# A change to a kernel

A Trainium2 kernel in raw Bass. Each change is traced through the code before it is run; then its result is given, and at the end why.

## The inputs

From the reference program:

~~~python
D_MODEL = 1024
BATCH = 1
SEQ = 128
DEPTH = 2
DEC_BATCH = 1
DEC_SEQ = 512
PAST_LEN = 128
GRID_W = 64
MIX_W = D_MODEL
N_HEADS = 4
QK_DIM = 64
V_DIM = 2 * QK_DIM
ATTN_W = N_HEADS * V_DIM
F_GROUPS = 4
F_CH = (MIX_W - ATTN_W) // F_GROUPS
FOURIER_W = F_GROUPS * F_CH
QK_W = N_HEADS * 2 * QK_DIM
IN_W = 2 * QK_W + ATTN_W + FOURIER_W
ROPE_THETA = 10000.0
Q_BLOCK = 128
D_FF = 2816
N_EXPERTS = 8
TOP_K = 2
D_FF_E = 1024
N_DENSE = (DEPTH + 1) // 2
N_MOE = DEPTH // 2
N_MOD = 6
EPS = 1e-6
kernel_name = "hybrid_diffattn_fnet_prefix_dit_step"
_drawn_inputs = setup_inputs
def setup_inputs(seed: int = 0) -> dict:
    key = jax.random.key(seed)
    ks = jax.random.split(key, 24)
    D = D_MODEL
    def nrm(k, shape, s):
        return jax.random.normal(k, shape, jnp.float32) * s
    return {
        "x_prompt": nrm(ks[0], (BATCH, SEQ, D), 1.0),
        "x_sample": nrm(ks[1], (DEC_BATCH, DEC_SEQ, D), 1.0),
        "cache_k": nrm(ks[2], (DEC_BATCH, DEPTH, PAST_LEN, N_HEADS, 2, QK_DIM), 1.0),
        "cache_v": nrm(ks[3], (DEC_BATCH, DEPTH, PAST_LEN, N_HEADS, V_DIM), 1.0),
        "c": nrm(ks[4], (DEC_BATCH, D), 1.0),
        "c_ctx": nrm(ks[5], (D,), 1.0),
        "g_attn_pre": 1.0 + nrm(ks[6], (DEPTH, D), 0.05),
        "g_attn_post": 1.0 + nrm(ks[7], (DEPTH, D), 0.05),
        "g_ffn_pre": 1.0 + nrm(ks[8], (DEPTH, D), 0.05),
        "g_ffn_post": 1.0 + nrm(ks[9], (DEPTH, D), 0.05),
        "w_ada": nrm(ks[10], (DEPTH, D, N_MOD * D), 0.5 * D ** -0.5),
        "b_ada": nrm(ks[11], (DEPTH, N_MOD * D), 0.01),
        "w_in": nrm(ks[12], (DEPTH, D, IN_W), D ** -0.5),
        "lam_params": nrm(ks[13], (DEPTH, 4, QK_DIM), 0.1),
        "g_subln": 1.0 + nrm(ks[14], (DEPTH, V_DIM), 0.05),
        "w_fnet": nrm(ks[15], (DEPTH, F_GROUPS, F_CH, F_CH), F_CH ** -0.5),
        "w_out": nrm(ks[16], (DEPTH, MIX_W, D), MIX_W ** -0.5),
        "w_gate": nrm(ks[17], (N_DENSE, D, D_FF), D ** -0.5),
        "w_up": nrm(ks[18], (N_DENSE, D, D_FF), D ** -0.5),
        "w_down": nrm(ks[19], (N_DENSE, D_FF, D), D_FF ** -0.5),
        "w_router": nrm(ks[20], (N_MOE, D, N_EXPERTS), D ** -0.5),
        "e_gate": nrm(ks[21], (N_MOE, N_EXPERTS, D, D_FF_E), D ** -0.5),
        "e_up": nrm(ks[22], (N_MOE, N_EXPERTS, D, D_FF_E), D ** -0.5),
        "e_down": nrm(ks[23], (N_MOE, N_EXPERTS, D_FF_E, D), D_FF_E ** -0.5),
    }
def setup_inputs(seed=0):
    import zlib
    import numpy as np
    out = dict(_drawn_inputs(seed))
    spreads = {}
    factors = {}
    for name, (base, spread) in spreads.items():
        noise = np.random.default_rng([zlib.crc32(name.encode()), seed]).standard_normal(out[name].shape)
        drawn = base * np.exp(spread * noise) if base else spread * noise
        out[name] = __import__('jax').numpy.asarray(drawn.astype(out[name].dtype))
    for name, factor in factors.items():
        out[name] = (out[name] * factor).astype(out[name].dtype)
    return out
~~~

## The kernel

This version passes the check below. Parts that the changes do not touch are left out, as marked.

~~~python
import math
from contextlib import ExitStack
import numpy as np
import concourse.bass as bass
from concourse import mybir
from concourse.alu_op_type import AluOpType as ALU
F32 = mybir.dt.float32
F32R = mybir.dt.float32r
U32 = mybir.dt.uint32
I32 = mybir.dt.int32
ACT = mybir.ActivationFunctionType
AX = mybir.AxisListType
D = 1024
KC = D // 128
L = 2
T_LAT, T_CTX, PAST = 512, 128, 128
T = T_LAT + T_CTX
NT = T // 128
H, QK, V = 4, 64, 128
G = 4
F_DENSE, F_EXP, E = 2816, 1024, 8
UNIT = 2048
RING = 3
FIRST = 8
# ... lines 25 to 36 left out
BANK = 512
# ... lines 38 to 57 left out
def stat_no(l, kind, t=0):
    if kind == "pre_a" and l == 0:
        return t + 1
    if kind == "sub":
        return l * 21 + 6
    base = {"post_a": 6 + 21 * l, "pre_f": 6 + 21 * l, "post_f": 16 + 21 * l, "pre_a": 16}[kind]
    if kind == "post_f" and l == L - 1:
        return base + t + 1
    if kind[:4] == "post":
        return base + max(2 * t - 1, 0) + 1
    return base + min(2 * t + 2, 2 * NT - 1) + 1
def stat_col(l, kind, t=0):
    return l * 40 + {"pre_a": 0, "sub": 20, "post_a": 5, "pre_f": 10, "post_f": 15}[kind] + t
# ... lines 71 to 76 left out
        self.i, self.per, self.at = i, per, list(self.total)
# ... lines 78 to 85 left out
        before, k = self.total[b], self.per.get(b, 0) if self.i is not None else 0
# ... lines 87 to 89 left out
def build(nc, dram, out):
# ... lines 91 to 93 left out
    with ExitStack() as ctx:
        def sem(name):
            return ctx.enter_context(nc.semaphore(name))
        top = [(nc.sbuf_base + 31) // 32 * 32]
        def at(name, shape, dt, offset):
            return nc.alloc_sbuf_tensor_at(name, shape, dt, offset=offset)
# ... lines 100 to 109 left out
        act_off = top[0]
        hn_h = sb("hn_h", [128, KC, T], F32R)
        hn_l = sb("hn_l", [128, KC, T], F32R)
        half_kc = KC // 2 * T * 4
        mx_h = at("mx_h", [128, KC, T], F32R, act_off)
        mx_l = at("mx_l", [128, KC, T], F32R, act_off + 2 * half_kc)
        junk = at("junk", [128, NT, D], F32, act_off)
        o_all = at("o_all", [128, NT, H * V], F32, act_off + half_kc)
        probs = at("probs", [128, 2, 2, T], F32, act_off + 3 * half_kc)
        o_sq = at("o_sq", [128, NT, H * V], F32, act_off + 3 * half_kc)
        eacc = at("eacc", [128, NT, D], F32, act_off)
        xg = at("xg", [128, KC, 2, SLOTS], F32R, act_off + 20480)
        y_l = [at("y_l0", [128, D], F32R, act_off + 36864), at("y_l1", [128, D], F32R, x_off + 14336)]
# ... lines 123 to 125 left out
        m_off = top[0]
        top[0] += 51200
        fT = at("fT", [128, G, T], F32, m_off)
        qT = at("qT", [128, H, T], F32, m_off + 10240)
        kT = at("kT", [128, H, T + PAST], F32, m_off + 20480)
        vt = at("vt", [128, NT + 1, H * V], F32, m_off + 32768)
        rope_t = at("rope_t", [128, T_LAT], F32, m_off + 45056)
# ... lines 133 to 139 stand in the diff
        hid_l = at("hid_l", [128, 2, T], F32R, m_off + 10240)
        acc = at("acc", [128, NT, D], F32, m_off + 25600)
        z = at("z", [128, NT, D], F32, m_off + 25600)
        ht_h = at("ht_h", [128, NT, D], F32R, m_off)
        ht_l = at("ht_l", [128, NT, D], F32R, m_off + 20480)
        junk2 = at("junk2", [128, NT, D], F32, m_off)
        pick = at("pick", [128, NT, SLOTS], F32R, m_off + 40960)
        pickT = at("pickT", [128, 2, T], F32R, m_off + 46080)
        gate_off = top[0]
        gate_bc = sb("gate_bc", [128, 2, D])
        w_fn = at("w_fn", [128, G * 128], F32, gate_off)
        m12 = at("m12", [128, G, 2, 128], F32, gate_off + 2048)
# ... lines 152 to 154 left out
        ident, rot, c128, s128 = (consts[:, 128 * i:128 * (i + 1)] for i in range(4))
# ... lines 156 to 169 left out
        ssq = sb("ssq", [128, L * 40])
        msq = sb("msq", [128, L * 40])
        rstd = sb("rstd", [128, L * 40])
# ... lines 173 to 177 left out
        gsub = sb("gsub", [128, L])
# ... lines 179 to 215 left out
        ps = ctx.enter_context(nc.psum_tensor("ps", [128, 8 * BANK], F32))
        def bank(b, lo, hi):
            return ps[:, b * BANK + lo:b * BANK + hi]
# ... lines 219 to 224 left out
        bank_full = [sem(f"bank_full{b}") for b in range(8)]
        bank_free = [sem(f"bank_free{b}") for b in range(8)]
        params_landed, x_landed = sem("params_landed"), sem("x_landed")
# ... lines 228 to 233 left out
        ssq_ready, rstd_ready = sem("ssq_ready"), sem("rstd_ready")
# ... lines 235 to 239 left out
        o_ready = sem("o_ready")
        sub_v_ready, sub_h_ready, mxa_ready = sem("sub_v_ready"), sem("sub_h_ready"), sem("mxa_ready")
        m12_ready = sem("m12_ready")
        zh_ready, zl_ready = sem("zh_ready"), sem("zl_ready")
# ... lines 244 to 260 left out
        fills = Fills()
# ... lines 262 to 269 left out
        def _(pe):
            mm = nc.tensor.matmul
            def fill(key, b):
                before = fills.next(key, b)
                if not (isinstance(before, int) and before == 0):
                    pe.wait_ge(bank_free[b], before)
            def all_read():
                for b in range(8):
                    if fills.total[b]:
                        pe.wait_ge(bank_free[b], fills.total[b])
# ... lines 280 to 350 left out
            def proj_in(l):
# ... lines 352 to 367 left out
                for u in range(6, 8):
                    n = unit_no["in", l, u]
                    pe.wait_ge(wl_ready, n + 1)
                    for t in range(NT):
# ... lines 372 to 378 left out
                        last.then_inc(bank_full[b], 1)
                all_read()
            def attention(l):
# ... lines 382 to 386 left out
                def turn_probs(s):
# ... lines 388 to 393 left out
                    last.then_inc(bank_full[4], 1)
                def values(s):
# ... lines 396 to 402 left out
                    last.then_inc(bank_full[6], 1)
                for s, (h, t) in enumerate(steps):
                    pe.wait_ge(rope_ready, 2 * H * l + 2 * h + 2)
# ... lines 406 to 415 left out
                    last.then_inc(bank_full[0], 1)
# ... lines 417 to 426 left out
                    if s and ADA_STEPS[l][t] == 0:
                        values(s - 1)
                if turn is not None:
                    ada_turn(turn)
                turn_probs(len(steps) - 1)
# ... lines 432 to 441 stand in the diff
                        b = 2 + (2 * t + g2) % 6
                        fill(("z", l, t, g2), b)
                        for g in (2 * g2, 2 * g2 + 1):
# ... lines 445 to 461 stand in the diff
                    for g in range(G):
# ... lines 463 to 468 stand in the diff
                                          start=(i == 0 and t == 0 and j == 0), stop=(i == 1 and t == 3 and j == 2),
                                          skip_group_check=True)
                        if i == 1:
# ... lines 472 to 477 stand in the diff
                        for j, (zz, w) in enumerate(((z_h, dft_h), (z_h, dft_l), (z_l, dft_h))):
# ... lines 479 to 485 stand in the diff
                    for hf in range(2):
                        b = 4 + 2 * cond + hf
                        fill(("gate_bc", g, cond, hf), b)
                        for c in range(4):
                            last = mm(bank(b, c * 128, (c + 1) * 128), gcol[:, 4 * hf + c, cond:cond + 1].broadcast_to([128, 128]),
                                      ident, start=True, stop=True)
# ... lines 492 to 509 stand in the diff
                            if kh == 1:
                                last.then_inc(bank_full[b], 1)
                            elif t == NT - 1:
                                last.then_inc(sums_used, 1)
            def hidden(l, key, n0, i, slots, k):
                for part, name in enumerate(("gate", "up")):
# ... lines 516 to 518 left out
                    for j in range(2):
                        b = 2 * j
                        fill((key, name, j), b)
                        three([bank(b, 0, HALF), bank(b + 1, 0, HALF)],
                              lambda w, kk, j=j: w[:, kk * COLS + j * 128:kk * COLS + j * 128 + 128],
                              [(0, HALF), (HALF, T)], slots[part], range(KC)).then_inc(bank_full[b], 1)
            def down(l, key, n, i, slot, k):
                pe.wait_ge(wl_ready, n + 1 + i * k)
                pe.wait_ge(hid_ready, 2 + (i * 2 if k else 2 * (N_BLK - 1)))
                for t in range(NT):
                    for hf in range(2):
# ... lines 530 to 537 left out
                        last.then_inc(bank_full[b], 1)
# ... lines 539 to 550 left out
            def gather(key, chunks):
                for c in chunks:
# ... lines 553 to 558 left out
                    last.then_inc(bank_full[b], 1)
            def experts():
# ... lines 561 to 585 left out
                def turn(i, tiles):
                    pe.wait_ge(xg_act, 4 + i * 4)
                    pe.wait_ge(xg_dve, 4 + i * 4)
                    for j, (kind, q) in enumerate(EXP_UNITS):
# ... lines 590 to 622 left out
                        if j == 1:
                            for st, b in ((0, 2), (1, 3)):
# ... lines 625 to 628 left out
                                last.then_inc(bank_full[b], 1)
# ... lines 630 to 633 left out
                            last.then_inc(bank_full[4], 1)
# ... lines 635 to 639 left out
                            last.then_inc(bank_full[5], 1)
# ... lines 641 to 646 left out
                    for r in range(2 * NT):
# ... lines 648 to 654 left out
                        last.then_inc(bank_full[r % 4], 1)
                pe.wait_ge(trips_ready, 1)
                trips = pe.value_load(trips_i[0:1, 0:1], min_val=E, max_val=ROUNDS * E)
                with pe.Fori(0, trips) as i:
# ... lines 659 to 663 left out
                    with pe.Else():
                        fills.total = list(before)
                        turn(i, 1)
                    fills.leave(1)
            pe.wait_ge(params_landed, 80)
            pe.wait_ge(pool_const, 2)
            fill(("lam",), 0)
            pe.wait_ge(lam_v, 1)
            mm(bank(0, 0, 2 * L), ones[0:64, :], lam2[:, :, :].rearrange("p l a -> p (l a)"),
               start=True, stop=True).then_inc(bank_full[0], 1)
            pe.wait_ge(cond_ready, 1)
            pe.wait_ge(dft_ready, 1)
            for u in range(FIRST):
                ada(u, 6 + u % 2)
                if u:
                    ada_turn(u - 1, 5)
            ada_turn(FIRST - 1, 5)
# ... lines 681 to 686 stand in the diff
                first = first_products(unit_no["gate", 0, 0], [(("first", 0), "gate", j) for j in range(2)])
                turn_norm(l, "pre_f", first if l == 0 else router_products)
                (dense, experts)[l]()
        def full(eng, key, i=0, back=0):
            b, first, k = fills.named[key]
            first -= back * k
            eng.wait_ge(bank_full[b], first + i * k if k else first)
# ... lines 694 to 710 left out
        def free(ins, key):
            ins.then_inc(bank_free[fills.named[key][0]], 1)
        @block.sync
        def _(sp):
            sp.dma_start(consts[:, :], dram["consts"]).then_inc(params_landed, 16)
            sp.dma_start(vcol[:, :, :], dram["vcol"]).then_inc(params_landed, 16)
            sp.dma_start(lamt[:, :, :], dram["lam"]).then_inc(params_landed, 16)
            sp.dma_start(w_rt[:, :, :], dram["w_router"]).then_inc(params_landed, 16)
            sp.dma_start(w_fn[:, :], dram["w_fnet"][0]).then_inc(params_landed, 16)
            def unit(n, i=0, k=0, slot=None):
# ... lines 721 to 725 left out
                src = dram["stream"][n] if not k else dram["stream"][bass.ds(n + i * k, 1)].rearrange("a p n -> p (a n)")
                sp.dma_start(raw[s][:, :], src).then_inc(raw_landed[s], 16)
            def expert(e, turn):
                for j in range(N_EU):
                    m = N_STATIC + j
# ... lines 731 to 737 stand in the diff
            for l in range(L):
                first = unit_no["in", l, 0]
                while n < first + RING + 1:
                    unit(n)
                    n += 1
                multiplied(sp, first)
                sp.dma_start(kT[:, :, T_LAT:T], dram["cache_k"][l]).then_inc(cache_landed, 16)
                sp.dma_start(vt[:, NT, :], dram["cache_v"][l]).then_inc(cache_landed, 16)
                ready = unit_no["in", l, 7] + 1
                while n < ready + RING:
                    unit(n)
                    n += 1
                sp.wait_ge(k_out, H * (l + 1))
                sp.wait_ge(v_out, 2 * NT * (l + 1))
                sp.dma_start(out["new_k"][l], kT[:, :, T:T + T_CTX]).then_inc(stored, 16)
                sp.dma_start(out["new_v"][l], vt[:, 4, :]).then_inc(stored, 16)
                if l == 1:
                    sp.wait_ge(x_ready, 2 * NT)
                    sp.dma_start(w_fn[:, :], dram["w_fnet"][1]).then_inc(params_landed, 16)
# ... lines 757 to 790 left out
        def _(pool):
# ... lines 792 to 795 left out
            def split(n, i=0, k=0, count=1):
                s = n % RING
                pool.wait_ge(wh_ready, n + 1 + i * k)
                nc.gpsimd.tensor_tensor(wl[s][:, :], raw[s][:, :], wh[s][:, :].bitcast(F32), ALU.subtract).then_inc(wl_ready, count)
            def rsqrt(l, kind, width, no, count=1):
                c = stat_col(l, kind, no)
                pool.wait_ge(ssq_ready, stat_no(l, kind, no))
                nc.gpsimd.tensor_scalar(msq[:, c:c + count], ssq[:, c:c + count], 1.0 / width, EPS, ALU.mult, ALU.add).then_inc(pool_step, 1)
                steps[0] += 1
                pool.wait_ge(pool_step, steps[0])
                nc.gpsimd.tensor_tensor(rstd[:, c:c + count], msq[:, c:c + count], mhalf[:, 0:count], ALU.pow).then_inc(rstd_ready, 1)
# ... lines 807 to 813 left out
            def upto(n1):
                nonlocal n
                while n < n1:
                    split(n)
                    n += 1
            for l in range(L):
                if l == 0:
# ... lines 821 to 827 stand in the diff
                upto(unit_no["cos", l, 0] + 2)
                rsqrt(l, "sub", V, 0, 20)
                upto(min(unit_no["gate", l, 0] + 1, N_STATIC))
                two_norms((l, "post_a"), (l, "pre_f"))
                if l == 0:
# ... lines 833 to 861 left out
        def _(act):
            chain = [0]
            def split(n, i=0, k=0):
# ... lines 865 to 868 left out
                nc.scalar.copy(wh[s][:, :], raw[s][:, :]).then_inc(wh_ready, 1)
            def square(l, kind, src, t, to):
                c = stat_col(l, kind, t)
                nc.scalar.activation(to[:, t, :], src[:, t, :], ACT.Square, accum_out=ssq[:, c:c + 1]).then_inc(ssq_ready, 1)
            def normalise(l, kind, t):
                act.wait_ge(rstd_ready, stat_no(l, kind, t))
                c = stat_col(l, kind, t)
                nc.scalar.activation(z[:, t, :], x[:, t, :], ACT.Copy, scale=rstd[:, c:c + 1]).then_inc(z_ready, 1)
# ... lines 877 to 914 left out
            nc.scalar.copy(dft_h[:, :], consts[:, 256:512]).then_inc(act_const, 1)
            nc.scalar.copy(rt_h[:, :, :], w_rt[:, :, :]).then_inc(act_const, 1)
# ... lines 917 to 926 left out
            for l in range(L):
                n_in = unit_no["in", l, 0]
                norm_high(l, "pre_a")
                for u in range(6):
                    ahead(n_in + u)
                    for j in range(2):
                        c = 2 * u + j
                        if c < 4:
                            full(act, ("in", l, c))
                            nc.scalar.copy(qT[:, c, :].rearrange("p (a n) -> p a n", a=2), pair(2 * (c % 4))).then_inc(q_out, 1)
                            act.wait_ge(q_out, H * l + c + 1)
                            act.nop().then_inc(bank_free[2 * (c % 4)], 1)
                        if c >= 8:
                            full(act, ("in", l, c))
                            nc.scalar.copy(fT[:, c - 8, :].rearrange("p (a n) -> p a n", a=2), pair(2 * (c % 4))).then_inc(f_out, 1)
                            act.wait_ge(f_out, G * l + c - 8 + 1)
                            act.nop().then_inc(bank_free[2 * (c % 4)], 1)
# ... lines 944 to 946 left out
                def turned(s):
                    full(act, ("aT", l, s))
                    w = T if s % NT < 4 else 128
                    nc.scalar.copy(aT[:, s % 2, 0:w], bank(4, 0, w)).then_inc(aT_ready, 1)
                    act.wait_ge(aT_ready, 20 * l + s + 1)
                    act.nop().then_inc(bank_free[4], 1)
                for s in range(H * NT):
# ... lines 954 to 957 left out
                    for m in range(2):
                        src = pair(2 * m) if t < 4 else bank(2 * m, 0, T_CTX)
                        dst = probs[:, s % 2, m, 0:T].rearrange("p (a n) -> p a n", a=2) if t < 4 else probs[:, s % 2, m, 0:T_CTX]
# ... lines 961 to 965 left out
                    act.nop().then_inc(bank_free[0], 1)
                    for _ in range(ADA_STEPS[l][t]):
                        ahead(nu)
                        nu += 1
                turned(H * NT - 1)
                for t in range(NT):
# ... lines 972 to 987 stand in the diff
                norm_high(l, "pre_f")
                nb = N_BLK
                if l == 1:
                    break
# ... lines 992 to 995 left out
                def high(i, k):
                    for j in range(2):
                        act.wait_ge(hv_ready, j + 1 + (i * 2 + 2 if k else 0))
                        nc.scalar.copy(hid_h[:, j, :], sg[:, j, :]).then_inc(hid_h_ready, 1)
# ... lines 1000 to 1003 left out
                act.nop().then_inc(bank_free[0], 1)
                act.nop().then_inc(bank_free[2], 1)
# ... lines 1006 to 1008 left out
                with act.Fori(0, nb - 1) as i:
# ... lines 1010 to 1014 left out
                    act.nop().then_inc(bank_free[0], 1)
                    act.nop().then_inc(bank_free[2], 1)
# ... lines 1017 to 1028 left out
            def exp_split(j, i):
                m = N_STATIC + j
                act.wait_ge(raw_landed[m % RING], 16 * (m // RING + 1) + i * (16 * N_EU // RING))
                nc.scalar.copy(wh[m % RING][:, :], raw[m % RING][:, :]).then_inc(wh_ready, 1)
            for j in range(RING):
                exp_split(j, 0)
            for t in range(NT):
                for i, ht in enumerate((ht_h, ht_l)):
                    full(act, ("ht", i, t))
                    b = fills.named["ht", i, t][0]
                    nc.scalar.copy(ht[:, t, :], ps[:, b * BANK:b * BANK + D]).then_inc(ht_ready, 1)
                    act.wait_ge(ht_ready, 2 * t + i + 1)
                    act.nop().then_inc(bank_free[b], 1)
# ... lines 1042 to 1095 left out
        def _(dve):
            v = nc.vector
            chain = [0]
            def link(ins):
                chain[0] += 1
                ins.then_inc(dve_step, 1)
                dve.wait_ge(dve_step, chain[0])
# ... lines 1103 to 1108 left out
            def ada_col(l, u):
                full(dve, ("ada_col", l, u))
                b = fills.named["ada_col", l, u][0]
                v.tensor_tensor(modc[:, l, 2 * u:2 * u + 2, :], bank(b, BANK - 4, BANK).rearrange("p (j a) -> p j a", j=2),
                                vcol[:, l, V_BADA + 2 * u:V_BADA + 2 * u + 2].unsqueeze(2).broadcast_to([128, 2, 2]),
                                ALU.add).then_inc(mod_ready, 1)
                dve.wait_ge(mod_ready, 24 * l + u + 1)
                dve.nop().then_inc(bank_free[b], 1)
            def modulation(l, kind):
# ... lines 1118 to 1120 left out
                v.tensor_tensor(mulc[:, m, :, :], mulc[:, m, :, :],
                                vcol[:, l, vg:vg + KC].unsqueeze(2).broadcast_to([128, KC, 2]), ALU.mult).then_inc(mul_ready, 1)
            def norm_low(l, kind):
                m = 2 * l + (kind == "pre_f")
                for c in range(KC):
                    dve.wait_ge(nrm_h_ready, KC * m + c + 1)
                    v.tensor_tensor(hn_l[:, c, :], nrm_v[:, c % 2, :], hn_h[:, c, :].bitcast(F32), ALU.subtract).then_inc(hn_ready, 1)
# ... lines 1128 to 1133 left out
            def attention(l):
                col = None
                todo = [(0, u) for u in range(8, 24)] + [(1, u) for u in range(8)] if l == 0 else [(1, u) for u in range(8, 24)]
                def drain_o(s):
                    h, t = divmod(s, NT)
                    full(dve, ("o", l, s))
                    v.tensor_copy(o_all[:, t, h * V:(h + 1) * V], bank(6, 0, V)).then_inc(o_ready, 1)
                    dve.wait_ge(o_ready, 21 * l + s + 1)
                    dve.nop().then_inc(bank_free[6], 1)
                for s in range(H * NT):
# ... lines 1144 to 1152 left out
                    v.tensor_scalar(nmx[:, :], smx[:, :], -SCALE, None, ALU.mult).then_inc(nmax_ready, 1)
                    dve.wait_ge(exp_ready, 40 * l + 2 * s + 2)
                    link(v.reciprocal(rsum[:, :], ssum[:, :]))
                    link(v.tensor_scalar(rneg[:, :], rsum[:, 1:2], nlam[:, l:l + 1], None, ALU.mult))
                    p0, p1 = probs[:, s % 2, 0, 0:w], probs[:, s % 2, 1, 0:w]
                    link(v.tensor_scalar(p0, p0, rsum[:, 0:1], None, ALU.mult))
                    v.scalar_tensor_tensor(out=p0, in0=p1, scalar=rneg[:, 0:1], in1=p0, op0=ALU.mult, op1=ALU.add).then_inc(a_ready, 1)
# ... lines 1160 to 1164 left out
                        if s and a == 0:
                            drain_o(s - 1)
                    if s and ADA_STEPS[l][t] == 0:
                        drain_o(s - 1)
                assert not todo
# ... lines 1170 to 1189 stand in the diff
                        dve.wait_ge(zh_ready, 10 * l + r + 1)
                        v.tensor_tensor(z_l[:, t, 2 * g2:2 * g2 + 2, :], bank(2 + r % 6, 0, 512).rearrange("p (g e) -> p g e", g=2),
# ... lines 1192 to 1215 stand in the diff
                    dve.wait_ge(mf_ready, 2 * G * l + g + 1)
                    dve.nop().then_inc(bank_free[g], 1)
                dve.wait_ge(mf_h_ready, 5 * l + 5)
                v.tensor_tensor(mx_l[:, 4:8, T_LAT:T], bank(4, 0, 512).rearrange("p (g n) -> p g n", g=4),
# ... lines 1220 to 1225 stand in the diff
                v.tensor_tensor(gcol[:, :, :], modc[:, l, vec * KC:(vec + 1) * KC, :],
                                vcol[:, l, gain:gain + KC].unsqueeze(2).broadcast_to([128, KC, 2]), ALU.mult).then_inc(gcol_ready, 1)
            def gate_rows(g):
                for cond in range(2):
                    for hf in range(2):
                        full(dve, ("gate_bc", g, cond, hf))
                        v.tensor_copy(gate_bc[:, cond, hf * 512:(hf + 1) * 512], bank(4 + 2 * cond + hf, 0, 512)).then_inc(gate_ready, 1)
                dve.wait_ge(gate_ready, 4 * (g + 1))
                for b in range(4, 8):
                    dve.nop().then_inc(bank_free[b], 1)
            def residual(l, kind, t):
                r = 2 * l + (kind == "post_f")
                y = eacc if (l, kind) == (1, "post_f") else acc
                dve.wait_ge(rstd_ready, stat_no(l, kind, t))
                c = stat_col(l, kind, t)
                link(v.scalar_tensor_tensor(out=y[:, t, :], in0=y[:, t, :], scalar=rstd[:, c:c + 1],
# ... lines 1242 to 1244 left out
                v.tensor_tensor(x[:, t, :], x[:, t, :], y[:, t, :], ALU.add).then_inc(x_ready, 1)
            def products(l, key, i, k):
                for j in range(2):
                    full(dve, (key, "up", j), i)
                    view = sg[:, j, :].rearrange("p (a n) -> p a n", a=2)
                    v.tensor_tensor(view, view, pair(2 * j), ALU.mult).then_inc(hv_ready, 1)
                dve.wait_ge(hv_ready, 2 + (i * 2 + 2 if k else 0))
                dve.nop().then_inc(bank_free[0], 1)
                dve.nop().then_inc(bank_free[2], 1)
            def low_hidden(l, i, k):
                for j in range(2):
                    dve.wait_ge(hid_h_ready, j + 1 + (i * 2 + 2 if k else 0))
                    v.tensor_tensor(hid_l[:, j, :], sg[:, j, :], hid_h[:, j, :].bitcast(F32), ALU.subtract).then_inc(hid_ready, 1)
            def add_down(l, key, i, k, rs):
                for r in rs:
# ... lines 1260 to 1262 left out
                    v.tensor_tensor(a, a, bank(4 + r % 4, 0, 512), ALU.add).then_inc(bank_free[4 + r % 4], 1)
            def route():
# ... lines 1265 to 1267 left out
                dve.nop().then_inc(bank_free[0], 1)
                full(dve, ("logits",))
                link(v.tensor_copy(logit[:, :, :].rearrange("p t e -> p (t e)"), bank(0, 0, NT * E)))
                dve.nop().then_inc(bank_free[0], 1)
# ... lines 1272 to 1275 left out
                v.tensor_tensor(gdif[:, :], top8[:, :, 1], top8[:, :, 0], ALU.subtract).then_inc(gexp_ready, 1)
# ... lines 1277 to 1327 left out
            def experts():
# ... lines 1329 to 1333 left out
                with dve.Fori(0, trips) as i:
# ... lines 1335 to 1375 left out
                    for r in range(2 * NT):
# ... lines 1377 to 1379 left out
                        v.tensor_tensor(a, a, bank(r % 4, 0, 512), ALU.add).then_inc(bank_free[r % 4], 1)
                dve.drain().then_inc(y_ready, NT)
            params = 80
            dve.wait_ge(params_landed, params)
            lt = lamt[:, :, :].rearrange("p l (a b) -> p l a b", a=2)
            v.tensor_tensor(lam2[:, :, :], lt[:, :, :, 0], lt[:, :, :, 1], ALU.mult).then_inc(lam_v, 1)
            dve.wait_ge(cond_act, 2)
            v.tensor_tensor(cond_p[:, :, 2:4], cond_s[:, :, :], cond_p[:, :, 0:2].bitcast(F32), ALU.subtract).then_inc(cond_ready, 1)
            dve.wait_ge(act_const, 2)
            v.tensor_tensor(dft_l[:, :], consts[:, 256:512], dft_h[:, :].bitcast(F32), ALU.subtract).then_inc(dft_ready, 1)
            v.tensor_tensor(rt_l[:, :, :], w_rt[:, :, :], rt_h[:, :, :].bitcast(F32), ALU.subtract).then_inc(dft_ready, 1)
# ... lines 1391 to 1396 left out
            def low_first(n):
                dve.wait_ge(wh_ready, n + 1)
                v.tensor_tensor(wl[n % RING][:, :], raw[n % RING][:, :], wh[n % RING][:, :].bitcast(F32), ALU.subtract).then_inc(wl_first, 1)
# ... lines 1400 to 1407 left out
            for l in range(L):
                norm_low(l, "pre_a")
                for c in range(4, 8):
# ... lines 1411 to 1416 left out
                    v.tensor_copy(kT[:, c - 4, T:T + T_CTX], bank(b + 1, T_LAT - HALF, HALF)).then_inc(k_out, 1)
                    dve.wait_ge(k_out, H * l + c - 3)
                    dve.nop().then_inc(bank_free[b], 1)
                for c in range(2 * H):
                    full(dve, ("rot", l, c))
                    a = (qT if c % 2 == 0 else kT)[:, c // 2, 0:T_LAT]
                    link(v.tensor_tensor(rope_t[:, :], bank(c, 0, T_LAT), sin_r, ALU.mult))
                    dve.nop().then_inc(bank_free[c], 1)
                    link(v.tensor_tensor(a, a, cos_r, ALU.mult))
                    v.tensor_tensor(a, a, rope_t[:, :], ALU.add).then_inc(rope_ready, 1)
                    dve.wait_ge(rope_ready, 2 * H * l + c + 1)
                for u in range(2):
                    for t in range(NT):
                        full(dve, ("val", l, u, t))
# ... lines 1431 to 1436 stand in the diff
                def mixed(hf, t):
                    full(dve, ("mix", l, hf, t))
                    b = (5 * hf + t) % 8
                    v.tensor_copy(acc[:, t, hf * 512:(hf + 1) * 512], bank(b, 0, 512)).then_inc(y_ready if hf else dve_step, 1)
                    if hf == 0:
# ... lines 1442 to 1445 left out
                    dve.nop().then_inc(bank_free[b], 1)
# ... lines 1447 to 1449 left out
                gate_column(2 * l + 1)
# ... lines 1451 to 1469 left out
                def summed(t):
                    rs = (2 * t, 2 * t + 1)
                    add_down(l, ("last", l), 0, 0, rs)
                    for r in rs:
                        dve.wait_ge(bank_free[4 + r % 4], fills.named[(("last", l), "down", r)][1])
                    dve.nop().then_inc(y_ready, 1)
# ... lines 1476 to 1506 left out
def kernel(x_prompt, x_sample, cache_k, cache_v, c, c_ctx, g_attn_pre, g_attn_post, g_ffn_pre, g_ffn_post,
# ... lines 1508 to 1511 left out
    A = np.asarray
    consts, cos5, sin5 = shape_constants()
    def wide(w, u):
        return A(w)[:, u * COLS:(u + 1) * COLS].reshape(KC, 128, COLS).transpose(1, 0, 2).reshape(128, UNIT)
    def rows(w, r, n):
        w = A(w)[r:r + n]
        return w.reshape(n // 128, 128, w.shape[1]).transpose(1, 0, 2).reshape(128, UNIT)
    in_cols = [0, 1, 2, 3, 6, 7, 4, 5]
    units = plan_units()
    stream = np.empty((len(units), 128, UNIT), np.float32)
    for n, (kind, l, u) in enumerate(units):
        e, q = divmod(u, EXP_BLK)
        if kind == "ada":
            stream[n] = wide(w_ada[l], u)
        elif kind == "in":
            stream[n] = wide(w_in[l], in_cols[u])
        elif kind == "cos":
            stream[n] = cos5
# ... lines 1530 to 1536 stand in the diff
            stream[n] = wide(w_up[0], u) if l == 0 else wide(e_up[0][e], q)
        else:
            stream[n] = rows(w_down[0], u * COLS, COLS) if l == 0 else rows(e_down[0][e], q * COLS, COLS)
    vrows = np.zeros((L, 128, 128), np.float32)
    for l in range(L):
        parts = [b_ada[l], g_attn_pre[l], g_attn_post[l], g_ffn_pre[l], g_ffn_post[l], c[0], c_ctx, g_subln[l]]
        flat = np.concatenate([A(p).reshape(-1, 128) for p in parts], axis=0)
        vrows[l, :flat.shape[0]] = flat
    x_all = np.concatenate([A(x_sample)[0], A(x_prompt)[0]], axis=0)
    arrays = {
        "stream": stream,
# ... lines 1548 to 1550 left out
        "lam": A(lam_params).transpose(2, 0, 1),
# ... lines 1552 to 1568 left out
~~~

## The check

Each version is built for the chip and then run in the instruction-level simulator with its race detector on. The run must end, and the outputs must be finite and agree with the reference within bounds. A version can fail by a data race, a semaphore race, a deadlock, NaN or inf, wrong values, a read of memory that it has not written, or a refusal by the build. The simulator fills memory that was never written with NaN and refuses most reads of bytes that still belong to an earlier tile. The race detector takes semaphore waits and drains, with what follows from them, as order. Queue order serves between TensorE's matmuls and transposes, except in the row-tile case below; on another engine it does not order a compute instruction's write after an earlier compute instruction's read, whatever the distance. It also counts as data races, when nothing orders them, two engines on one PSUM bank and 32-partition quadrant, reads included; two matmuls from different row tiles of one tiling mode into one bank and quadrant; and two Pool instructions in which different Q7 cores both read or both write the same 16 partitions, the cores being counted from each operand's start partition. A wait on an engine's compute instruction covers its earlier compute instructions. Most reads of SBUF or PSUM bytes last written under another tensor's name are refused, padding included.

## Change 1, to the kernel above

~~~diff
--- before.py
+++ after.py
@@ -133,7 +133,8 @@
         aT = at("aT", [128, 2, T], F32, m_off + 45056)
         z_h = at("z_h", [128, NT, G, 256], F32R, m_off + 10240)
         z_l = at("z_l", [128, NT, G, 256], F32R, m_off + 30720)
-        sub_v = at("sub_v", [128, 2, T], F32, act_off + 3 * half_kc)
+        o_norm = at("o_norm", [128, NT, H * V], F32, m_off)
+        sub_v = at("sub_v", [128, 2, T], F32, m_off + 10240)
         nrm_v = at("nrm_v", [128, 2, T], F32, m_off)
         sg = at("sg", [128, 2, T], F32, m_off)
         hid_h = at("hid_h", [128, 2, T], F32R, m_off + 5120)
@@ -432,10 +433,14 @@
                 values(len(steps) - 1)
                 assert n == unit_no["cos", l, 0], (l, n, unit_no["cos", l, 0])
                 all_read()
+            def channel_transform(l):
+                if l == 1:
+                    pe.wait_ge(params_landed, 96)
+                for i, m in enumerate((c128, s128)):
+                    b = (0, 7)[i]
+                    fill(("m12", l, i), b)
+                    mm(bank(b, 0, 512), m, w_fn[:, :], start=True, stop=True).then_inc(bank_full[b], 1)
             def fourier(l):
-                for i, m in enumerate((c128, s128)):
-                    fill(("m12", l, i), i)
-                    mm(bank(i, 0, 512), m, w_fn[:, :], start=True, stop=True).then_inc(bank_full[i], 1)
                 pe.wait_ge(m12_ready, 2 * (l + 1))
                 for t in range(NT):
                     for g2 in range(2):
@@ -445,17 +450,6 @@
                             last = mm(bank(b, 256 * (g % 2), 256 * (g % 2) + 256), fT[:, g, t * 128:(t + 1) * 128],
                                       m12[:, g, :, :].rearrange("p a e -> p (a e)"), start=True, stop=True)
                         last.then_inc(bank_full[b], 1)
-                all_read()
-                pe.wait_ge(o_ready, 20 * (l + 1) + l + 1)
-                for h in range(H):
-                    b = 2 * h
-                    fill(("sub", l, h), b)
-                    for t in range(NT):
-                        last = nc.tensor.transpose(bank(b, t * 128, (t + 1) * 128), o_all[:, t, h * V:(h + 1) * V], ident)
-                    last.then_inc(bank_full[b], 1)
-                all_read()
-                gate_rows(2 * l)
-                pe.wait_ge(zl_ready, 2 * NT * (l + 1))
                 for i, name in enumerate(("cos", "sin")):
                     n = unit_no[name, l, 0]
                     pe.wait_ge(wl_ready, n + 1)
@@ -463,6 +457,8 @@
                         if i == 0:
                             fill(("mf", l, g), g)
                         for t in range(4):
+                            if i == 0:
+                                pe.wait_ge(zl_ready, 2 * NT * l + 2 * t + g // 2 + 1)
                             for j, (zz, w) in enumerate(((z_h, wh), (z_h, wl), (z_l, wh))):
                                 last = mm(bank(g, 0, T_LAT), zz[:, t, g, i * 128:(i + 1) * 128],
                                           w[n % RING][:, t * 512:(t + 1) * 512],
@@ -472,6 +468,7 @@
                             last.then_inc(bank_full[g], 1)
                         elif g == G - 1:
                             last.then_inc(sums_used, 1)
+                pe.wait_ge(zl_ready, 2 * NT * (l + 1))
                 fill(("mfc", l), 4)
                 for g in range(G):
                     for i in range(2):
@@ -479,7 +476,16 @@
                             last = mm(bank(4, g * 128, (g + 1) * 128), zz[:, 4, g, i * 128:(i + 1) * 128],
                                       w[:, i * 128:(i + 1) * 128], start=(i == 0 and j == 0), stop=(i == 1 and j == 2))
                 last.then_inc(bank_full[4], 1)
-                all_read()
+                pe.wait_ge(o_ready, 21 * (l + 1))
+                for h in range(H):
+                    b = (6, 0, 2, 4)[h]
+                    if h == 1:
+                        all_read()
+                    fill(("sub", l, h), b)
+                    for t in range(NT):
+                        last = nc.tensor.transpose(bank(b, t * 128, (t + 1) * 128), o_norm[:, t, h * V:(h + 1) * V], ident)
+                    last.then_inc(bank_full[b], 1)
+                gate_rows(2 * l)
             def gate_rows(g):
                 pe.wait_ge(gcol_ready, g + 1)
                 for cond in range(2):
@@ -492,18 +498,19 @@
                         last.then_inc(bank_full[b], 1)
             def proj_out(l):
                 pe.wait_ge(mf_ready, 2 * G * (l + 1))
-                pe.wait_ge(mxa_ready, H * (l + 1))
                 for hf in range(2):
                     for kh in range(2):
                         n = unit_no["out", l, 2 * hf + kh]
                         pe.wait_ge(wl_ready, n + 1)
+                        if kh == 1:
+                            pe.wait_ge(mxa_ready, H * (l + 1))
                         for t in range(NT):
                             b = (5 * hf + t) % 8
                             if kh == 0:
                                 fill(("mix", l, hf, t), b)
                             for k in range(4):
                                 for j, (xp, w) in enumerate(((mx_h, wh), (mx_h, wl), (mx_l, wh))):
-                                    last = mm(bank(b, 0, 512), xp[:, 4 * kh + k, t * 128:(t + 1) * 128],
+                                    last = mm(bank(b, 0, 512), xp[:, 4 * (1 - kh) + k, t * 128:(t + 1) * 128],
                                               w[n % RING][:, k * 512:(k + 1) * 512],
                                               start=(kh == 0 and k == 0 and j == 0), stop=(kh == 1 and k == 3 and j == 2),
                                               skip_group_check=True)
@@ -681,6 +688,7 @@
             for l in range(L):
                 turn_norm(l, "pre_a", first_products(unit_no["in", l, 0], [("in", l, 0), ("in", l, 1)]))
                 proj_in(l)
+                channel_transform(l)
                 attention(l)
                 fourier(l)
                 proj_out(l)
@@ -731,7 +739,7 @@
                     sp.wait_ge(wl_ready, m - RING + 1 + turn * N_EU)
                     sp.dma_start(raw[m % RING][:, :], dram["stream"][bass.ds(m + e * N_EU, 1)].rearrange("a p n -> p (a n)")).then_inc(raw_landed[m % RING], 16)
             n = 0
-            while n < 2 * RING:
+            while n < FIRST:
                 unit(n)
                 n += 1
             sp.dma_start(x[:, :, :], dram["x"]).then_inc(x_landed, 16)
@@ -821,7 +829,7 @@
                     for n in range(1, FIRST):
                         if n not in vector_low:
                             split(n, count=1 + (n - 1 in vector_low))
-                        if n == FIRST - 2:
+                        if n == FIRST - 1:
                             for t in range(NT):
                                 rsqrt(0, "pre_a", D, t)
                     n = FIRST
@@ -972,16 +980,17 @@
                     for g2 in range(2):
                         full(act, ("z", l, t, g2))
                         nc.scalar.copy(z_h[:, t, 2 * g2:2 * g2 + 2, :], bank(2 + (2 * t + g2) % 6, 0, 512).rearrange("p (g e) -> p g e", g=2)).then_inc(zh_ready, 1)
-                for h in range(H):
-                    act.wait_ge(sub_v_ready, H * l + h + 1)
-                    nc.scalar.copy(mx_h[:, h, :], sub_v[:, h % 2, :]).then_inc(sub_h_ready, 1)
                 ahead(unit_no["cos", l, 0])
                 ahead(unit_no["sin", l, 0])
+                act.wait_ge(o_ready, 21 * (l + 1))
                 for g in range(G):
                     full(act, ("mf", l, g))
                     nc.scalar.copy(mx_h[:, 4 + g, 0:T_LAT], bank(g, 0, T_LAT)).then_inc(mf_h_ready, 1)
                 full(act, ("mfc", l))
                 nc.scalar.copy(mx_h[:, 4:8, T_LAT:T], bank(4, 0, 512).rearrange("p (g n) -> p g n", g=4)).then_inc(mf_h_ready, 1)
+                for h in range(H):
+                    act.wait_ge(sub_v_ready, H * l + h + 1)
+                    nc.scalar.copy(mx_h[:, h, :], sub_v[:, h % 2, :]).then_inc(sub_h_ready, 1)
                 for u in range(4):
                     ahead(unit_no["out", l, u])
                 two_norms((l, "post_a"), (l, "pre_f"), junk2)
@@ -1170,20 +1179,15 @@
                 if col:
                     ada_col(*col)
                 drain_o(H * NT - 1)
-            def fourier(l):
+            def channel_transform(l):
                 for i in range(2):
-                    if i == 0 and l == 1:
-                        dve.wait_ge(params_landed, 96)
                     full(dve, ("m12", l, i))
-                    v.tensor_scalar(m12[:, :, i, :], bank(i, 0, 512).rearrange("p (g e) -> p g e", g=G),
+                    b = (0, 7)[i]
+                    v.tensor_scalar(m12[:, :, i, :], bank(b, 0, 512).rearrange("p (g e) -> p g e", g=G),
                                     1.0 if i == 0 else -1.0, None, ALU.mult).then_inc(m12_ready, 1)
                     dve.wait_ge(m12_ready, 2 * l + i + 1)
-                    dve.nop().then_inc(bank_free[i], 1)
-                gate_column(2 * l)
-                link(v.tensor_tensor(o_sq[:, :, :], o_all[:, :, :], o_all[:, :, :], ALU.mult))
-                c = stat_col(l, "sub")
-                v.tensor_reduce(ssq[:, c:c + 20], o_sq[:, :, :].rearrange("p t (h e) -> p (t h) e", h=H), AX.X, ALU.add).then_inc(ssq_ready, 1)
-                dve.wait_ge(ssq_ready, stat_no(l, "sub"))
+                    dve.nop().then_inc(bank_free[b], 1)
+            def fourier(l):
                 for t in range(NT):
                     for g2 in range(2):
                         r = 2 * t + g2
@@ -1192,24 +1196,14 @@
                                         z_h[:, t, 2 * g2:2 * g2 + 2, :].bitcast(F32), ALU.subtract).then_inc(zl_ready, 1)
                         dve.wait_ge(zl_ready, 10 * l + r + 1)
                         dve.nop().then_inc(bank_free[2 + r % 6], 1)
+                gate_column(2 * l)
+                link(v.tensor_tensor(o_sq[:, :, :], o_all[:, :, :], o_all[:, :, :], ALU.mult))
+                c = stat_col(l, "sub")
+                v.tensor_reduce(ssq[:, c:c + 20], o_sq[:, :, :].rearrange("p t (h e) -> p (t h) e", h=H), AX.X, ALU.add).then_inc(ssq_ready, 1)
+                dve.wait_ge(ssq_ready, stat_no(l, "sub"))
                 dve.wait_ge(rstd_ready, stat_no(l, "sub"))
-                o3 = o_all[:, :, :].rearrange("p t (h e) -> p (t h) e", h=H)
-                v.tensor_tensor(o3, o3, rstd[:, c:c + 20].unsqueeze(2).broadcast_to([128, 20, V]), ALU.mult).then_inc(o_ready, 1)
-                def low(h):
-                    dve.wait_ge(sub_h_ready, H * l + h + 1)
-                    v.tensor_tensor(mx_l[:, h, :], sub_v[:, h % 2, :], mx_h[:, h, :].bitcast(F32), ALU.subtract).then_inc(mxa_ready, 1)
-                for h in range(H):
-                    full(dve, ("sub", l, h))
-                    if h >= 2:
-                        dve.wait_ge(mxa_ready, H * l + h - 1)
-                    v.tensor_scalar(sub_v[:, h % 2, :], bank(2 * h, 0, T), gsub[:, l:l + 1], None, ALU.mult).then_inc(sub_v_ready, 1)
-                    dve.wait_ge(sub_v_ready, H * l + h + 1)
-                    dve.nop().then_inc(bank_free[2 * h], 1)
-                    if h:
-                        low(h - 1)
-                low(H - 1)
-                gate_rows(2 * l)
-                dve.wait_ge(mxa_ready, H * (l + 1))
+                v.tensor_tensor(o_norm[:, :, :].rearrange("p t (h e) -> p (t h) e", h=H), o_all[:, :, :].rearrange("p t (h e) -> p (t h) e", h=H),
+                                rstd[:, c:c + 20].unsqueeze(2).broadcast_to([128, 20, V]), ALU.mult).then_inc(o_ready, 1)
                 for g in range(G):
                     dve.wait_ge(mf_h_ready, 5 * l + g + 1)
                     v.tensor_tensor(mx_l[:, 4 + g, 0:T_LAT], bank(g, 0, T_LAT), mx_h[:, 4 + g, 0:T_LAT].bitcast(F32), ALU.subtract).then_inc(mf_ready, 1)
@@ -1220,6 +1214,21 @@
                                 mx_h[:, 4:8, T_LAT:T].bitcast(F32), ALU.subtract).then_inc(mf_ready, 4)
                 dve.wait_ge(mf_ready, 2 * G * (l + 1))
                 dve.nop().then_inc(bank_free[4], 1)
+                def low(h):
+                    dve.wait_ge(sub_h_ready, H * l + h + 1)
+                    v.tensor_tensor(mx_l[:, h, :], sub_v[:, h % 2, :], mx_h[:, h, :].bitcast(F32), ALU.subtract).then_inc(mxa_ready, 1)
+                for h in range(H):
+                    full(dve, ("sub", l, h))
+                    b = fills.named["sub", l, h][0]
+                    if h >= 2:
+                        dve.wait_ge(mxa_ready, H * l + h - 1)
+                    v.tensor_scalar(sub_v[:, h % 2, :], ps[:, b * BANK:b * BANK + T], gsub[:, l:l + 1], None, ALU.mult).then_inc(sub_v_ready, 1)
+                    dve.wait_ge(sub_v_ready, H * l + h + 1)
+                    dve.nop().then_inc(bank_free[b], 1)
+                    if h:
+                        low(h - 1)
+                low(H - 1)
+                gate_rows(2 * l)
             def gate_column(g):
                 l, f = divmod(g, 2)
                 vec, gain = ((GT_A, V_GAPOST), (GT_F, V_GFPOST))[f]
@@ -1431,6 +1440,7 @@
                         v.tensor_copy(vt[:, t, u * 256:(u + 1) * 256], bank((5 * u + t) % 8, 0, 256)).then_inc(v_out, 1)
                         dve.wait_ge(v_out, 2 * NT * l + 5 * u + t + 1)
                         dve.nop().then_inc(bank_free[(5 * u + t) % 8], 1)
+                channel_transform(l)
                 attention(l)
                 fourier(l)
                 modulation(l, "pre_f")
@@ -1530,7 +1540,7 @@
         elif kind == "sin":
             stream[n] = sin5
         elif kind == "out":
-            stream[n] = rows(A(w_out[l])[:, (u // 2) * 512:(u // 2 + 1) * 512], (u % 2) * 512, 512)
+            stream[n] = rows(A(w_out[l])[:, (u // 2) * 512:(u // 2 + 1) * 512], (1 - u % 2) * 512, 512)
         elif kind == "gate":
             stream[n] = wide(w_gate[0], u) if l == 0 else wide(e_gate[0][e], q)
         elif kind == "up":
~~~

### Trace

**Step 1, the hunks in order.**
- Allocation: `o_norm` at m_off, 10240 B; `sub_v` moves to m_off+10240, 5120 B.
- PE: the m12 products move into `channel_transform`, banks 0 and 7, with a wait `params_landed` 96 at l=1.
- PE `fourier`: the early subln transposes, two `all_read`s and the early gate rows go.
- PE mf loop: waits on `zl_ready` per tile; a full wait before mfc.
- PE: transposes now follow mfc, banks 6, 0, 2, 4, reading `o_norm`, then gate rows.
- PE `proj_out`: K halves swapped, `mxa_ready` wait moved to kh==1.
- PE main: a call between `proj_in` and `attention`.
- SP: 8 units before x instead of 6.
- Pool: the first rsqrt comes after n=7 instead of n=6.
- ACT: `o_ready` wait, mf copies before sub copies.
- DVE: matching reorder, plus the `channel_transform` call.
- Host: w_out row halves swapped.

**Step 2, bytes of the new tensors.** fT occupies m_off..10240, exactly the range of `o_norm`. z_h is 10240..30720 with 4096 B per t, so `sub_v` (10240..15360) covers z_h t=0 and a quarter of t=1. Both lie inside the reserved 51200, so the space total does not move.

**Step 3, may `o_norm` overwrite fT while PE still reads it?** fT's last readers are the z products, r=9. DVE subtracts r=9 only after `zh_ready` 10l+10, which ACT raises after `full(act, ("z", l, t, g2))`. The `o_norm` write follows that in DVE's queue, so the PE reads are covered. PE reads `o_norm` after `pe.wait_ge(o_ready, 21 * (l + 1))`. The increments are 20 drains plus one norm, 21 per layer. The whole tensor is written first under its own name.

**Step 4, `sub_v` over z_h.** DVE's first write follows `full(dve, ("sub", l, h))`. PE issues those transposes after mf and mfc, and the increment covers its earlier matmuls. DVE's own reads of z_h end at `zl_ready` 10l+10, which it waits for. For h=2, `mxa_ready` 4l+1 is waited for, meaning low(0) has read slot 0, and low(0) itself waited for ACT's copy. For h=3 the value is 4l+2. The slots are safe.

**Step 5, mx over o_all and o_sq.** mx_h[:,4:8] is act_off+10240..20480, which is o_all. ACT's first write follows `act.wait_ge(o_ready, 21 * (l + 1))`, and DVE's last o_all read carries that increment. mx_l[:,4:8] is o_sq's range. DVE writes it after waiting on `ssq_ready` for the reduce. The old `mxa_ready` wait protected the old `sub_v` at that place, which has left it, so its removal costs nothing. mx_h[:,0:4] and mx_l[:,0:4] lie over hn, which PE finished in `proj_in`.

**Step 6, m12 and w_fn, now live through attention.** They share bytes with gate_bc: w_fn 0..2048, m12 2048..6144 of 8192. At l=0, gate_bc is written in DVE `gate_rows(0)` after `full` of products that PE issues after reading m12. At l=1, SP waits `x_ready` 10 (all layer 0 residuals, the last readers of gate_bc) before the w_fn DMA. PE waits 96 (80+16), and DVE's m12 write waits for PE's bank_full, so the chain is complete. Lines 152 to 154 are left out, so whether another tensor shares these bytes cannot be seen.

Could the wait for 96 deadlock? Before that DMA, SP needs `k_out` 8 and `v_out` 20, which DVE gives before its `channel_transform`. The units up to in7+3 need in7 split, which PE has already waited for in `proj_in`. It closes.

**Step 7, banks 0 and 7 for m12.** `all_read` ends `proj_in`. DVE frees both banks after `m12_ready` 2l+1 and 2l+2, and attention's later fills wait on those totals through `fill`. Both queues place m12 before attention, and the named counts agree.

**Step 8, z to mf.** z uses banks 2..7: r=0 bank 2, r=5 bank 7, r=6 bank 2, r=9 bank 5. mf fills banks 0..3. Banks 0 and 1 are free from attention's `all_read`; 2 and 3 wait for r=6 and r=7 to be freed, after both ACT and DVE have read. The wait for g=0, t=0 is 10l+1; for g=2, t=1 it is 10l+4; for g=3, t=3 it is 10l+8. DVE counts r+1 = 2t+g2+1, the same numbers. mfc, t=4, waits 10(l+1).

**Step 9, transposes are 640 columns wide and cross into bank b+1.** h=0 takes 6 and 7, while `fill` asks only for 6. Bank 7's last reader is z r=5; PE already waited `zl_ready` 10(l+1), which covers it. h=1..3 take 0/1, 2/3, 4/5, after `all_read`. That `all_read` counts bank 6 with sub 0 in it. DVE frees it with no need of sub 1, since low(0) comes only in the h=1 trip. DVE reaches sub 0 after mf and mfc, which need ACT's copies, which need `o_ready`, already given.
Gate rows use 4..7: bank 4 waits for sub 3's single read of 4 and 5, so bank 5 follows in PE order. Bank 6 was freed by sub 0, bank 7 in the same read. In `proj_out`, bank 0 waits for sub 1, which also covers bank 1; bank 2 covers 3; bank 4 waits for the gate copy.

**Step 10, a cycle among ACT, Pool and DVE?** Pool splits through sin (`upto(cos+2)`), then rsqrt waits for `ssq_ready`. DVE raises it after z_l, needing only ACT's z_h copies. ACT does `ahead(cos)` and `ahead(sin)` before its `o_ready` wait, so Pool gets wh for both. PE needs nothing more from ACT for cos and sin. The body of `ahead` is left out; a unit two or three further would need only cos or sin consumed, which PE reaches.

**Step 11, the values.** PE kh=0 reads chunks 4+k with unit u=2hf, whose host rows are (1-0)*512 = 512..1023; kh=1 reads chunks 0..3 with rows 0..511. The sum is the same. start and stop stay on kh=0 and kh=1. `mf_ready` 8(l+1) guards kh=0, `mxa_ready` 4(l+1) guards kh=1. DVE scales sub from `fills.named`, the same bank that PE filled.

**Step 12, later reuse.** ACT's junk2 covers `o_norm` and `sub_v`. It follows `y_ready`, after mix hf=1, after PE's mxa wait, after low(3). Ordered.

**Step 13, start-up.** SP now issues units 6 and 7 before x. Slots recur after 3, so they need units 3 and 4 consumed. If ACT waited for x before splitting unit 4, this would lock. Those ACT lines (917 to 926) are left out. Pool's x-dependent rsqrt now comes after split 7, so Pool does not block any first unit. PE's ada turns do not read x in the printed lines. No printed line forms a cycle.

**Step 14, weighing.** No printed access is left without order and no count disagrees. The riskiest new access is `sub_v` over z_h, closed by `full(dve, ("sub", l, h))` with the transposes issued after mfc; the cross-bank write of h=0 into bank 7 is closed by `pe.wait_ge(zl_ready, 2 * NT * (l + 1))`. The remaining doubt is a start-up hang in the unseen ACT lines. The forecast is a pass.

Verdict before the run: it passes the check (chance of passing: 82 in 100).

### Result

The version passed the check.

## Why change 1 passed

A near version failed with a data race:

~~~text
PsumBankConflict: PSUM bank conflict (core 0): DVE READ(ps) and the earlier PE WRITE(ps) both use PSUM bank 1, partitions 0-31, and nothing orders them: the earlier instruction is PE instruction #1013 and engine DVE is only synchronized with PE instructions through #1011.
Prior Instruction I-1287 :  PE Matmult out=[dt.float32@ps_set+512:[[4096, 128], [1, 320]]] in=[dt.float32@kT_77_set+320:[[3072, 64], [1, 320]], dt.float32@qT_76_set:[[2560, 64], [1, 128]]] start_tensor_calc=True stop_tensor_calc=True tile_size=(64, 128) tile_position=(0, 0) 
[cut]
~~~

From that version to this one:

~~~diff
--- before.py
+++ after.py
@@ -438,6 +438,7 @@
                     pe.wait_ge(params_landed, 96)
                 for i, m in enumerate((c128, s128)):
-                    fill(("m12", l, i), i)
-                    mm(bank(i, 0, 512), m, w_fn[:, :], start=True, stop=True).then_inc(bank_full[i], 1)
+                    b = (0, 7)[i]
+                    fill(("m12", l, i), b)
+                    mm(bank(b, 0, 512), m, w_fn[:, :], start=True, stop=True).then_inc(bank_full[b], 1)
             def fourier(l):
                 pe.wait_ge(m12_ready, 2 * (l + 1))
@@ -1182,8 +1183,9 @@
                 for i in range(2):
                     full(dve, ("m12", l, i))
-                    v.tensor_scalar(m12[:, :, i, :], bank(i, 0, 512).rearrange("p (g e) -> p g e", g=G),
+                    b = (0, 7)[i]
+                    v.tensor_scalar(m12[:, :, i, :], bank(b, 0, 512).rearrange("p (g e) -> p g e", g=G),
                                     1.0 if i == 0 else -1.0, None, ALU.mult).then_inc(m12_ready, 1)
                     dve.wait_ge(m12_ready, 2 * l + i + 1)
-                    dve.nop().then_inc(bank_free[i], 1)
+                    dve.nop().then_inc(bank_free[b], 1)
             def fourier(l):
                 for t in range(NT):
~~~

The easiest place to break was the bank of the second `m12` product. It now runs just before attention, whose score products span bank pairs. ACT reads them as `pair(2 * m)`, 640 columns over banks 0/1 and 2/3 for a latent tile, and their release shows as `act.nop().then_inc(bank_free[0], 1)`. Bank 1 is therefore likely entered on a wait for bank 0 alone.

The near version kept `bank(i, 0, 512)`, so product 1 sat in bank 1. DVE freed bank 0 after its first `m12` read, and PE could start the first scores while DVE was still reading bank 1. The message names that pair: a DVE read and PE's `ps_set+512` write from `kT` and `qT`, both on bank 1, with DVE synchronized only through #1011 and the write being #1013.

`b = (0, 7)[i]` on both engines keeps bank 0, whose `fill` waits for DVE's release, and moves the other product to 7, outside the pairs. The printed aT copy takes 640 columns from bank 4 (4/5), and values use 6. Whatever else attention puts in bank 7 is in left-out lines; the pass shows it ordered. The PSUM page's rule is to guard by bank × quadrant; the message applies it.

On a chip. No chip run of this version is shown, and a pass in the simulator leaves that open.

The trace in hindsight. The outcome was right, but the decisive point was covered thinly. Step 7 says attention's "later fills wait on those totals through `fill`"; that holds for bank 0, and it never asks which neighbouring bank the 640-column scores enter, the one question that separates this version from the near one. Step 9 asked exactly that for the transposes and closed it soundly. For bank 7 inside attention, step 7 rested on left-out lines. Steps 6 (other tensors over `gate_bc`), 10 (the body of `ahead`) and 13 (ACT's start-up) also rested on unseen lines; the pass settles these doubts for the simulator.

To carry over. When a product is moved next to code whose PSUM accesses span two banks but wait on one bank's semaphore, list both banks of every pair and check that the moved product's bank is not the unguarded second one.
